# A change to a kernel

A Trainium2 kernel in raw Bass. Each change is traced through the code before it is run; then its result is given, and at the end why.

## The inputs

From the reference program:

~~~python
D_MODEL = 1024
BATCH = 1
SEQ = 256
DEPTH = 1
EPS = 1e-6
A_GROUPS = 8
A_GROUP_DIM = D_MODEL // A_GROUPS
A_WIDTH = A_GROUPS * A_GROUP_DIM
CHUNK = 128
B_HEADS = 8
B_HEAD_DIM = D_MODEL // 16
B_V_DIM = 2 * B_HEAD_DIM
QK_WIDTH = B_HEADS * 2 * B_HEAD_DIM
B_WIDTH = B_HEADS * B_V_DIM
Q_BLOCK = 128
IN_COLS = 2 * A_WIDTH + 2 * QK_WIDTH + B_WIDTH
N_GROUPS = 4
EXPERTS_PER_GROUP = 8
N_EXPERTS = N_GROUPS * EXPERTS_PER_GROUP
TOP_K = 2
D_EXPERT = D_MODEL // 4
MOE_BLOCK = 128
DEPTH_2 = 2
GRID_W = 64
CTX_LEN = 256
HEAD_DIM = 64
ATTN_W = D_MODEL // 2
N_Q_HEADS = ATTN_W // HEAD_DIM
N_KV_HEADS = N_Q_HEADS // 4
Q_PER_KV = N_Q_HEADS // N_KV_HEADS
KV_W = N_KV_HEADS * HEAD_DIM
POOL_W = D_MODEL // 4
POOL_WINDOWS = (2, 4, 8, 16)
N_POOL_GROUPS = len(POOL_WINDOWS)
POOL_GROUP_W = POOL_W // N_POOL_GROUPS
FFT_W = D_MODEL // 4
N_FFT_GROUPS = 4
FFT_GROUP_W = FFT_W // N_FFT_GROUPS
MIX_W = ATTN_W + POOL_W + FFT_W
IN_W = ATTN_W + 2 * KV_W + POOL_W + FFT_W
def setup_inputs(seed=0):
    out = dict(first_inputs(seed))
    for name, value in second_inputs(seed + 1).items():
        if name != "x":
            out[name + "_2"] = value
    return out
def setup_inputs(seed=0):
    import zlib
    import numpy as np
    out = dict(_drawn_inputs(seed))
    spreads = {}
    factors = {'v_norm_g': 14.325,
     'b_s': 8.96,
     'q_norm_g': 4.628,
     'k_norm_g': 3.259,
     'lambda_k1': 8.0,
     'lambda_q2': 8.0,
     'sub_norm_g': 12.29,
     'b_gate': 3.435,
     'b_rg': 31.397,
     'b_re': 17.588,
     'ctx_2': 4.879,
     'ada_b_2': 18.107,
     'q_gain_2': 40.918,
     'k_gain_2': 37.606,
     'pool_scale_2': 28.456,
     'norm2_g': 3.868,
     'c_ctx_2': 3.094,
     'ffn1_w_gu_2': 3.885,
     'ffn1_w_down_2': 3.96,
     'fft_w_2': 3.798,
     'ffn2_w_gu_2': 3.929,
     'ffn2_w_down_2': 3.912}
    for name, (base, spread) in spreads.items():
        noise = np.random.default_rng([zlib.crc32(name.encode()), seed]).standard_normal(out[name].shape)
        drawn = base * np.exp(spread * noise) if base else spread * noise
        out[name] = __import__('jax').numpy.asarray(drawn.astype(out[name].dtype))
    for name, factor in factors.items():
        out[name] = (out[name] * factor).astype(out[name].dtype)
    return out
~~~

## The kernel

This version passes the check below. Parts that the changes do not touch are left out, as marked.

~~~python
import math
from collections import Counter
from contextlib import ExitStack, contextmanager
from concourse import mybir
F32 = mybir.dt.float32
F32R = mybir.dt.float32r
ACT = mybir.ActivationFunctionType
ALU = mybir.AluOpType
AX = mybir.AxisListType.X
P = 128
D = 1024
KT = D // P
S = 256
TB = S // P
EPS = 1e-6
HEADS = 8
LAM_INIT = 0.8 - 0.6
N_GROUPS, PER_GROUP = 4, 8
N_EXPERTS = N_GROUPS * PER_GROUP
FE = D // 4
LAYERS = 2
D_FF = ((8 * D // 3 + 127) // 128) * 128
FT_HALF = D_FF // P // 2
N_MOD = 9
MODT = N_MOD * KT
HD = 64
BIG = 1e30
RAW_SLOTS = 4
HI_SLOTS = 2
CHUNK = 2048
SPLIT = CHUNK
N1, N2, BG, VG, CV, PS, FG, SN, QN, KN, QG2, KG2, N_COLS = 0, 8, 16, 32, 40, 56, 60, 68, 69, 70, 71, 73, 75
IDENT, MEAN_D, MEAN_P, MEAN_HD, ROT, DUP0, DUP1, DFT_C, DFT_S, N_MATS = range(10)
MOE_ORDER = [("w1", 0), ("w3", 0), ("w1", 1), ("w3", 1), ("w2", 0), ("w1", 2), ("w3", 2), ("w2", 1),
             ("w1", 3), ("w3", 3), ("w2", 2), ("w2", 3)]
class Tally:
    def __init__(self, eng):
        self.eng, self.n, self.turn, self.per = eng, Counter(), None, {}
        self.pos = self.used = 0
    def at(self, key, back=0):
        v = self.n[key] - back
        if self.turn is not None and self.per.get(key):
            v = self.turn * self.per[key] + v
        return v
    def next(self, key, by=1):
        self.n[key] += by
        return self.at(key)
    @contextmanager
    def loop(self, turns, per):
        before = Counter(self.n)
        with self.eng.Fori(0, turns) as i:
            self.turn, self.per = i, per
            yield i
        self.turn = None
        grown = {k: v - before[k] for k, v in self.n.items() if v != before[k]}
        assert grown == {k: v for k, v in per.items() if v}, (grown, per)
        for k, v in grown.items():
            self.n[k] += v * (turns - 1)
    def take(self):
        s = self.pos % RAW_SLOTS
        self.pos += 1
        self.next(f"fill{s}")
        return s
    def use(self):
        s = self.used % RAW_SLOTS
        self.used += 1
        return s, self.next(f"used{s}")
def ring_counts(pos, chunks, *kinds):
    out = Counter()
    for i in range(chunks):
        for kind in kinds:
            out[f"{kind}{(pos + i) % RAW_SLOTS}"] += 1
    return out
def build(nc, a, out, comb_rows):
    ctx = ExitStack()
    with ctx:
        def sem(name):
            return ctx.enter_context(nc.semaphore(name))
        base = 16512
        cursor = [base]
        def sb(name, shape, dt=F32):
            n = 4
            for d in shape[1:]:
                n *= d
            h = nc.alloc_sbuf_tensor_at(name, shape, dt, offset=cursor[0])
            cursor[0] += (n + 31) // 32 * 32
            return h
        XC = sb("XC", [P, KT, 2 * S])
        hH, hL = (sb(n, [P, KT, 2 * S], F32R) for n in ("hH", "hL"))
        raw_at = cursor[0]
        RAW = [sb(f"RAW{i}", [P, CHUNK]) for i in range(RAW_SLOTS)]
        LO = [nc.alloc_sbuf_tensor_at(f"LO{i}", [P, CHUNK], F32R, offset=raw_at + 4 * CHUNK * i)
              for i in range(RAW_SLOTS)]
        HI = [sb(f"HI{i}", [P, CHUNK], F32R) for i in range(HI_SLOTS)]
        T = [sb(f"T{i}", [P, 512]) for i in range(6)]
        SQ = T[4:6]
        R = [sb(f"R{i}", [P, 512]) for i in range(2)]
        MATS = sb("MATS", [P, N_MATS, P])
        WR = sb("WR", [P, KT, N_GROUPS + N_EXPERTS])
        BR = sb("BR", [P, N_GROUPS + N_EXPERTS])
        PT = sb("PT", [P, N_COLS])
        ADB = sb("ADB", [P, LAYERS, MODT])
        MOD = sb("MOD", [P, LAYERS, MODT, 2])
        CS = sb("CS", [P, KT, 2])
        GQ = sb("GQ", [P, 2])
        ZERO = sb("ZERO", [P, 512])
        DESC = sb("DESC", [P, N_GROUPS + PER_GROUP])
        SM, SM2 = sb("SM", [P, 32]), sb("SM2", [P, 32])
        union = cursor[0]
        def at(kb, name, shape, dt=F32):
            return nc.alloc_sbuf_tensor_at(name, shape, dt, offset=union + 1024 * kb)
        QK = at(0, "QK", [P, 2 * HEADS, S])
        MH, ML = at(0, "MH", [P, KT, S], F32R), at(8, "ML", [P, KT, S], F32R)
        VB = at(16, "VB", [P, TB, D])
        ZB = at(24, "ZB", [P, KT, S])
        VA = at(32, "VA", [P, TB, D])
        WST = at(40, "WST", [P, KT, P])
        BSB = at(44, "BSB", [P, KT, P])
        YAH, YAL = at(48, "YAH", [P, KT, S], F32R), at(56, "YAL", [P, KT, S], F32R)
        YBH, YBL = at(64, "YBH", [P, KT, S], F32R), at(72, "YBL", [P, KT, S], F32R)
        XS = at(48, "XS", [P, 2, TB, D])
        WS = at(64, "WS", [P, KT, P])
        PA = at(68, "PA", [N_COLS, P])
        PB = at(69, "PB", [MODT, LAYERS, P])
        HF1 = at(72, "HF1", [P, KT, S])
        ND = at(80, "ND", [P, TB, S])
        LV = at(82, "LV", [P, 4, HD])
        CB = at(0, "CB", [P, N_EXPERTS, S])
        HIDH = [at(32 + 4 * i, f"HIDH{i}", [P, 2, S], F32R) for i in range(2)]
        HIDL = [at(34 + 4 * i, f"HIDL{i}", [P, 2, S], F32R) for i in range(2)]
        HF2 = at(40, "HF2", [P, KT, S])
        RT = at(48, "RT", [P, 12, 2 * 36])
        CT = at(52, "CT", [N_EXPERTS, S])
        aH, aL = at(0, "aH", [P, FT_HALF, 2 * S], F32R), at(22, "aL", [P, FT_HALF, 2 * S], F32R)
        HF = at(45, "HF", [P, KT, 2 * S])
        OUTB = at(0, "OUTB", [P, TB, D])
        XH, XL = at(0, "XH", [P, KT, 2 * S], F32R), at(16, "XL", [P, KT, 2 * S], F32R)
        QQ = at(32, "QQ", [P, 5, 2 * S])
        KD = at(42, "KD", [P, 2, 2 * S])
        VD = at(46, "VD", [P, 2 * TB, 2, 2, HD])
        AB = at(58, "AB", [P, 2 * S])
        PF = at(50, "PF", [P, 2 * TB, 2, S])
        POOL = at(61, "POOL", [P, 4, TB, S])
        DFT = at(69, "DFT", [P, 2, TB, S])
        TRIG = at(73, "TRIG", [P, 2, S])
        PWB = at(75, "PWB", [P, LAYERS, 2, P])
        FW = at(77, "FW", [P, LAYERS, 2, S])
        assert union + 1024 * 83 <= nc.sbuf_usable_end, (union + 1024 * 83 - nc.sbuf_usable_end)
        B = [ctx.enter_context(nc.psum_tensor(f"B{i}", [P, 512], F32)) for i in range(8)]
# ... lines 150 to 165 left out
        E = {n: sem(n) for n in names}
        dma_total = Counter()
        def mat(i):
            return MATS[:, i, :]
        def bank2(b):
            return B[b][:].rearrange("p (a n) -> p a n", a=2)
        def pair(x, j):
            return x[:, 2 * j:2 * j + 2, :].rearrange("p a n -> p (a n)")
        def attention_units(l):
            units = [(h, P * i, 0, 2 * S) for h in range(8) for i in range(TB)]
            if l + 1 < LAYERS:
                units += [(h, S + P * i, S, S) for h in range(8) for i in range(TB)]
            return units
        def bc(x, dim, shape):
            return x.unsqueeze(dim).to_broadcast(shape)
        block = ctx.enter_context(nc.Block())
        @block.sync
        def _(sp):
            t = Tally(sp)
            def chunk(first, second, words):
                s = t.take()
                if t.turn is not None or t.n[f"fill{s}"] > 1:
                    sp.wait_ge(slot_used[s], t.at(f"fill{s}", 1))
                h0 = words[0]
                sp.dma_start(RAW[s][:, 0:h0].rearrange("p (k n) -> p k n", n=first.shape[-1]), first)\
                    .then_inc(raw_loaded[s], 16)
                sp.dma_start(RAW[s][:, h0:h0 + words[1]].rearrange("p (k n) -> p k n", n=second.shape[-1]), second)\
                    .then_inc(raw_loaded[s], 16)
            def columns(w, c0):
                v = w.rearrange("(k p) n -> p k n", p=P)
                chunk(v[:, 0:4, c0:c0 + 256], v[:, 4:8, c0:c0 + 256], (1024, 1024))
            def ada(l):
                v = a["ada_w_2"][l].rearrange("(k p) (i n) -> p k i n", p=P, n=256)
                with t.loop(MODT // 8, ring_counts(t.pos, 4, "fill")) as i:
                    for c in range(4):
                        chunk(v[:, 0:4, i * 4 + c, :], v[:, 4:8, i * 4 + c, :], (1024, 1024))
            def ffn(l, gu, down):
                g = a[gu][l].rearrange("(k p) (t h n) -> p k t h n", p=P, t=2, h=2)
                w = a[down][l].rearrange("(h k p) n -> p h k n", p=P, h=2)
                with t.loop(2, ring_counts(t.pos, FT_HALF + KT, "fill")) as half:
                    for j in range(FT_HALF):
                        chunk(g[:, :, 0, half, j * P:(j + 1) * P], g[:, :, 1, half, j * P:(j + 1) * P], (1024, 1024))
                    for m in range(KT):
                        chunk(w[:, half, 0:6, m * P:(m + 1) * P], w[:, half, 6:11, m * P:(m + 1) * P], (768, 640))
                    t.pos += 1
            x_v = a["x"][0].rearrange("(b p) d -> p b d", p=P)
            c_v = a["ctx_2"][0].rearrange("(b p) d -> p b d", p=P)
            sp.dma_start(XS[:, 0], x_v).then_inc(E["x_loaded"], 16)
            sp.dma_start(XS[:, 1], c_v).then_inc(E["x_loaded"], 16)
            sp.dma_start(WS[:], a["w_s"][0].rearrange("g t s -> t g s")).then_inc(E["ws_loaded"], 16)
            for l in range(LAYERS):
# ... lines 217 to 258 left out
            def flat(x):
                while len(x.shape) > 1:
                    x = x.rearrange("a b c -> (a b) c") if len(x.shape) == 3 else x.rearrange("a b -> (a b)")
                return x
# ... lines 263 to 311 left out
        def _(ve):
            t = Tally(ve)
            V = nc.vector
            def link(ins):
                ins.then_inc(E["vec_step"], 1)
                ve.wait_ge(E["vec_step"], t.next("vec_step"))
            def got(name):
                ve.wait_ge(E[name], t.next(name))
            def products():
                s, n = t.use()
                ve.wait_ge(slot_used[s], n)
            def prep(words=CHUNK):
                s = t.take()
                ve.wait_ge(hi_done[s], t.next(f"split{s}"))
                V.tensor_tensor(LO[s][:, :words], RAW[s][:, :words], HI[s % HI_SLOTS][:, :words].bitcast(F32),
                                ALU.subtract).then_inc(lo_done[s], 1)
            def split(hi, lo, x, done):
                link(V.tensor_copy(hi, x))
                V.tensor_tensor(lo, x, hi.bitcast(F32), ALU.subtract).then_inc(E[done], 1)
            def rstd(mean, r):
                V.tensor_scalar(r, mean, EPS, None, ALU.add).then_inc(E["var_ready"], 1)
                got("std_ready")
                link(V.reciprocal(r, r))
            V.memset(ZERO[:], 0.0)
            got("params_done")
            V.tensor_copy(PT[:], B[0][:, 0:N_COLS])
            for l in range(LAYERS):
                ins = V.tensor_copy(ADB[:, l, :], B[0][:, P + l * P:P + l * P + MODT])
            link(ins)
            V.tensor_scalar(GQ[:, 0:1], PT[:, QN:QN + 1], HD ** -0.5, None, ALU.mult)
            V.tensor_scalar(GQ[:, 1:2], PT[:, SN:SN + 1], 1.0 - LAM_INIT, None, ALU.mult).then_inc(E["params_ready"], 1)
            ve.wait_ge(E["misc_loaded"], dma_total["misc"])
            lv = LV[:].rearrange("p (a b) d -> p a b d", b=2)
            prod = T[1][:, 0:2 * HD].rearrange("p (a d) -> p a d", a=2)
            link(V.tensor_tensor(prod, lv[:, :, 0, :], lv[:, :, 1, :], ALU.mult))
            V.tensor_reduce(SM[:, 0:2], prod, AX, ALU.add).then_inc(E["lam_sums"], 1)
            got("lam_exps")
            link(V.tensor_tensor(SM[:, 4:5], SM[:, 3:4], SM[:, 2:3], ALU.subtract))
            link(V.tensor_scalar(SM[:, 5:6], SM[:, 4:5], -LAM_INIT, None, ALU.add))
            neg_lam = SM[:, 5:6]
            for l in range(LAYERS):
                mod = MOD[:, l].rearrange("p (i m) v -> p i m v", m=8)
                bias = ADB[:, l].rearrange("p (i m) -> p i m", m=8)
                with t.loop(MODT // 8, {**ring_counts(t.used, 4, "used"), "mod_read": 0}) as i:
                    for _ in range(3):
                        t.use()
                    products()
                    V.tensor_tensor(mod[:, i, :, :], B[3][:, 0:16].rearrange("p (m v) -> p m v", v=2),
                                    bc(bias[:, i, :], 2, [P, 8, 2]), ALU.add).then_inc(E["mod_read"], 1)
                ve.wait_ge(E["mod_read"], MODT // 8 * (l + 1))
                for k in (1, 4, 7):
                    m = MOD[:, l, k * KT:(k + 1) * KT, :]
                    ins = V.tensor_scalar(m, m, 1.0, None, ALU.add)
                for k in (2, 8):
                    m = MOD[:, l, k * KT:(k + 1) * KT, :]
                    ins = V.tensor_scalar(m, m, 0.5, None, ALU.mult)
                link(ins)
            prep()
            def norm_first(hf, gain):
                got("stats_done")
                rstd(B[0][:, 0:S], R[0][:, :S])
                for k in range(KT):
                    link(V.scalar_tensor_tensor(hf[:, k, :], XC[:, k, 0:S], PT[:, gain + k:gain + k + 1], R[0][:, :S],
                                                ALU.mult, ALU.mult))
                    split(hH[:, k, 0:S], hL[:, k, 0:S], hf[:, k, :], "h_ready")
# ... lines 377 to 387 left out
            SC = [T[0][:, 0:2 * P].rearrange("p (c n) -> p c n", c=2), T[1][:].rearrange("p (c n) -> p c n", c=2)]
            ss = SM[:, 8:24].rearrange("p (b g) -> p b g", b=TB)
            for h in range(HEADS):
                for i in range(TB):
# ... lines 392 to 394 left out
                    for c in range(2):
                        V.scalar_tensor_tensor(SC[i][:, c, :], ND[:, i, 0:nk], 2.0 ** -(h + 1), B[6 * i + c][:, 0:nk],
                                               ALU.mult, ALU.add).then_inc(E["sc_read"], 1)
                        t.next("sc_read")
                    ve.wait_ge(E["sc_read"], t.at("sc_read"))
                    link(V.tensor_reduce(mx, SC[i], AX, ALU.max))
                    V.tensor_scalar(nm, mx, -1.0, None, ALU.mult).then_inc(E["max_ready"], 1)
                prep()
                for i in range(TB):
# ... lines 404 to 410 left out
                if h < 4:
# ... lines 412 to 421 left out
                    else:
# ... lines 423 to 431 left out
                        for g in range(KT):
# ... lines 433 to 438 left out
                            if g % 2:
                                ins.then_inc(E["zb_ready"], 1)
                        ve.wait_ge(E["zb_ready"], KT // 2)
                else:
                    j = h - 4
                    products()
                    V.tensor_tensor(T[2][:], B[4 + h % 2][:], pair(ZB, j), ALU.mult).then_inc(E["ya_ready"], 1)
                    ve.wait_ge(E["ya_ready"], 2 * j + 1)
                    split(pair(YAH, j), pair(YAL, j), T[2][:], "ya_ready")
            for j in range(4):
# ... lines 449 to 452 left out
            for j in range(4):
# ... lines 454 to 458 left out
                for n in range(2):
# ... lines 460 to 462 left out
                    V.tensor_tensor(T[4 + n][:], B[b + 2 + n][:], gates[n][:], ALU.mult).then_inc(E["up_read"], 1)
                ve.wait_ge(E["up_read"], 2 * (j + 1))
                link(V.tensor_tensor(T[4][:], T[4][:], T[5][:], ALU.add))
                split(pair(MH, j), pair(ML, j), T[4][:], "merged_ready")
# ... lines 467 to 473 left out
            NR = N_GROUPS + N_EXPERTS
            def rt(i, *dims):
                n = 1
                for d in dims:
                    n *= d
                x = RT[:, i, 0:TB * n].rearrange("p (b n) -> p b n", b=TB)
                return x.rearrange("p b (g j) -> p b g j", g=dims[0]) if len(dims) == 2 else x
            def last(x, n):
                return x.to_broadcast([P, TB, n])
            logits = rt(0, NR)
            V.tensor_tensor(logits, B[1][:, 0:TB * NR].rearrange("p (b n) -> p b n", b=TB), bc(BR[:], 1, [P, TB, NR]),
                            ALU.add).then_inc(E["logits_read"], 1)
            ve.wait_ge(E["logits_read"], 1)
            gl = logits[:, :, 0:N_GROUPS]
            el = logits[:, :, N_GROUPS:].rearrange("p b (g j) -> p b g j", g=N_GROUPS)
            m, s4, gate, kmax = (SM2[:, 8 + 2 * i:10 + 2 * i].unsqueeze(2) for i in range(4))
            def first_max(x, is_max, n, desc, key):
                link(V.tensor_tensor(key, is_max, bc(desc, 1, [P, TB, n]), ALU.mult))
                link(V.tensor_reduce(kmax, key, AX, ALU.max))
                link(V.tensor_tensor(x, key, last(kmax, n), ALU.is_equal))
            d4, e4, oh4, key4 = rt(1, 4), rt(2, 4), rt(3, 4), rt(4, 4)
            link(V.tensor_reduce(m, gl, AX, ALU.max))
            V.tensor_tensor(d4, gl, last(m, 4), ALU.subtract).then_inc(E["top_ready"], 1)
            ve.wait_ge(E["top_ready"], 1)
            link(V.tensor_scalar(key4, d4, 0.0, None, ALU.is_ge))
            first_max(oh4, key4, 4, DESC[:, 0:N_GROUPS], key4)
# ... lines 500 to 511 left out
            V.tensor_reduce(m, rest, AX, ALU.max).then_inc(E["m2_ready"], 1)
            ve.wait_ge(E["m2_ready"], 1)
            link(V.tensor_tensor(key8, rest, last(m, 8), ALU.is_equal))
            first_max(oh2, key8, 8, DESC[:, N_GROUPS:], key8)
# ... lines 516 to 528 left out
            V.tensor_copy(CT[:], B[2][0:N_EXPERTS, 0:S]).then_inc(E["combT_ready"], 1)
            ve.wait_ge(E["comb_loaded"], 16)
            cb = CB[:].rearrange("p (i e) n -> p i e n", e=4)
            with t.loop(N_EXPERTS // 4, {**ring_counts(t.used, 12, "used", "fill", "split"), "silu_ready": 4, "gated": 4,
                                         "vec_step": 8}) as i:
                for which, e in MOE_ORDER:
# ... lines 535 to 539 left out
                    got("silu_ready")
                    V.tensor_tensor(T[2 + e % 2][:], B[2 * (e % 2) + 1][:], T[e % 2][:], ALU.mult).then_inc(E["gated"], 1)
                    got("gated")
                    x = T[2 + e % 2][:].rearrange("p (f n) -> p f n", f=2)
# ... lines 544 to 551 left out
            def norm(n):
                got("stats_done")
                rstd(B[0][:, 0:n], R[0][:, :n])
                for k in range(KT + 1):
                    if k < KT:
                        V.tensor_tensor(HF[:, k, :n], XC[:, k, :n], R[0][:, :n], ALU.mult).then_inc(E["xn_ready"], 1)
                    if k >= 1:
                        got("hf_ready")
                        split(hH[:, k - 1, :n], hL[:, k - 1, :n], HF[:, k - 1, :n], "h_ready")
            def residual(l, gate, m, b, n):
                for v in range(n // S):
                    x = XC[:, m, v * S:(v + 1) * S]
                    ins = V.scalar_tensor_tensor(x, B[b][:, v * S:(v + 1) * S], MOD[:, l, gate * KT + m, v:v + 1], x,
                                                 ALU.mult, ALU.add)
                ins.then_inc(E["x_ready"], 1)
            def ffn(l, gate, n, lead):
                counts = {**ring_counts(t.used, FT_HALF + KT, "used", "fill", "split"), "silu_ready": FT_HALF,
                          "gated": FT_HALF, "vec_step": FT_HALF}
                with t.loop(2, counts):
                    if not lead:
                        prep()
                    for j in range(FT_HALF):
                        prep(CHUNK if j + 1 < FT_HALF else FT_HALF * P)
                        products()
                        got("silu_ready")
                        V.tensor_tensor(T[2 + j % 2][:, :n], B[2 * (j % 2) + 1][:, :n], T[j % 2][:, :n], ALU.mult)\
                            .then_inc(E["gated"], 1)
                        got("gated")
                        split(aH[:, j, :n], aL[:, j, :n], T[2 + j % 2][:, :n], "hid_ready")
                    for m in range(KT):
                        if m + 1 < KT:
                            prep(FT_HALF * P)
                        else:
                            t.pos += 1
                            if lead:
                                prep()
                        products()
                        residual(l, gate, m, 4 + m % 4, n)
                    t.used += 1
            def mix_split(x, m, p0, np_, c0, n):
                got("mix_hi")
                V.tensor_tensor(XL[p0:p0 + np_, m, c0:c0 + n], x, XH[p0:p0 + np_, m, c0:c0 + n].bitcast(F32),
                                ALU.subtract).then_inc(E["mix_ready"], 1)
            def mixers(l):
# ... lines 596 to 599 left out
                if l == 0:
                    ve.wait_ge(E["mix_consts_loaded"], dma_total["mix"])
                for i in range(6):
                    if i < 5:
# ... lines 604 to 625 left out
                for u in range(len(units) + 2):
                    if u < len(units):
# ... lines 628 to 630 left out
                        link(V.tensor_reduce(mx, B[u % 2][:, :nk], AX, ALU.max))
                        V.tensor_scalar(nm, mx, -(HD ** -0.5), None, ALU.mult).then_inc(E["max_ready"], 1)
                    if 1 <= u <= len(units):
                        h, q0, k0, nk = units[u - 1]
# ... lines 635 to 637 left out
                        e = T[(u - 1) % 2][:, :nk]
                        V.tensor_scalar(e, e, ri, None, ALU.mult).then_inc(E["prob_ready"], 1)
                    if u >= 2:
                        h, q0, k0, nk = units[u - 2]
# ... lines 642 to 664 left out
        def _(act):
            t = Tally(act)
            A = nc.scalar
            def got(name):
                act.wait_ge(E[name], t.next(name))
            def products():
                s, n = t.use()
                act.wait_ge(slot_used[s], n)
            def prep(words=CHUNK):
                s = t.take()
                before = (s + HI_SLOTS) % RAW_SLOTS
                act.wait_ge(raw_loaded[s], t.at(f"fill{s}") * 32)
                if t.n[f"fill{before}"]:
                    act.wait_ge(slot_used[before], t.at(f"fill{before}"))
                A.activation(HI[s % HI_SLOTS][:, :words], RAW[s][:, :words], ACT.Copy).then_inc(hi_done[s], 1)
            def root(r):
                got("var_ready")
                A.activation(r, r, ACT.Sqrt).then_inc(E["std_ready"], 1)
            def squares(n, fresh):
                for k in range(KT):
                    fresh(k)
                    if k >= 2:
                        got("sq_used")
                    A.activation(SQ[k % 2][:, :n], XC[:, k, :n], ACT.Square).then_inc(E["sq_ready"], 1)
                root(R[0][:, :n])
            for j in range(8):
                got("x_done")
                v, c = j // 4, j % 4
                A.activation(XC[:, 2 * c:2 * c + 2, v * S:(v + 1) * S], bank2((j + 1) % 8), ACT.Copy)\
                    .then_inc(E["x_copied"], 1)
            got("params_ready")
            A.activation(CS[:].rearrange("p k v -> p v k"), PT[:, CV:CV + 2 * KT].rearrange("p (v k) -> p v k", v=2),
                         ACT.Silu).then_inc(E["cs_ready"], 1)
            for i in range(2):
                got("ws_done")
                A.activation(WST[:, 4 * i:4 * i + 4, :].rearrange("p g t -> p (g t)"), B[1 + i][:], ACT.Copy)\
                    .then_inc(E["wst_ready"], 1)
            got("lam_sums")
            A.activation(SM[:, 2:4], SM[:, 0:2], ACT.Exp).then_inc(E["lam_exps"], 1)
            for s in range(RAW_SLOTS):
                for kind in ("fill", "used"):
                    t.n[f"{kind}{s}"] += LAYERS * MODT // 2 // RAW_SLOTS
            prep()
            def from_start(k):
                act.wait_ge(E["x_copied"], 8)
            squares(S, from_start)
            for c in range(12):
                prep()
# ... lines 713 to 720 left out
            SC = [T[0][:, 0:2 * P].rearrange("p (c n) -> p c n", c=2), T[1][:].rearrange("p (c n) -> p c n", c=2)]
            def head_out(h):
                got("pv_done")
                A.activation(QK[:, h, :], B[3][:, 0:S], ACT.Copy).then_inc(E["o_ready"], 1)
# ... lines 725 to 769 left out
            def by_pair(k):
                if k % 2 == 0:
                    got("x_ready")
            def by_tile(k):
                got("x_ready")
            squares(S, by_pair)
            def rt(i, n):
                return RT[:, i, 0:TB * n]
# ... lines 778 to 781 left out
            with t.loop(N_EXPERTS // 4, {**ring_counts(t.used, 12, "used", "fill"), "silu_ready": 0, "gated": 4}) as i:
                for which, e in MOE_ORDER:
# ... lines 784 to 790 left out
                    if e >= 2:
                        act.wait_ge(E["gated"], t.at("gated", 1))
                    else:
                        act.wait_ge(E["gated"], t.at("gated", e))
                    A.activation(T[e % 2][:], B[2 * (e % 2)][:], ACT.Silu).then_inc(E["silu_ready"], 1)
            def norm(l, shift, scale, n, fresh):
                squares(n, fresh)
                for k in range(KT):
                    got("xn_ready")
                    for v in range(n // S):
                        h = HF[:, k, v * S:(v + 1) * S]
                        ins = A.activation(h, h, ACT.Identity, bias=MOD[:, l, shift * KT + k, v:v + 1],
                                           scale=MOD[:, l, scale * KT + k, v:v + 1])
                    ins.then_inc(E["hf_ready"], 1)
            def ffn(n, lead):
                counts = {**ring_counts(t.used, FT_HALF + KT, "used", "fill"), "gated": FT_HALF, "gate_done": FT_HALF}
                with t.loop(2, counts):
                    if not lead:
                        prep()
                    for j in range(FT_HALF):
                        prep(CHUNK if j + 1 < FT_HALF else FT_HALF * P)
                        got("gate_done")
                        act.wait_ge(E["gated"], t.at("gated", min(j, 1)))
                        A.activation(T[j % 2][:, :n], B[2 * (j % 2)][:, :n], ACT.Silu).then_inc(E["silu_ready"], 1)
                        t.next("gated")
                        t.use()
                    for m in range(KT):
                        if m + 1 < KT:
                            prep(FT_HALF * P)
                        else:
                            t.pos += 1
                            if lead:
                                prep()
                        t.use()
                    t.used += 1
                t.n["x_ready"] += KT
            def mix_high(x, m, p0, np_, c0, n, **scale):
                A.activation(XH[p0:p0 + np_, m, c0:c0 + n], x, ACT.Copy, **scale).then_inc(E["mix_hi"], 1)
# ... lines 829 to 912 left out
        def _(pe):
# ... lines 914 to 917 left out
            def got(name):
                pe.wait_ge(E[name], t.next(name))
            def claim(b, reader):
                if b in release:
                    name, n = release[b]
                    pe.wait_ge(E[name], n)
                elif t.turn is not None:
                    pe.wait_ge(E[reader], turn_start[reader])
                release[b] = (reader, t.next(reader))
            @contextmanager
            def turns(n, counts, events):
                for name, v in release.values():
                    pe.wait_ge(E[name], v)
                release.clear()
                with t.loop(n, counts) as i:
                    for e in events:
                        turn_start[e] = t.at(e)
                    yield i
                for b, (name, _) in release.items():
                    release[b] = (name, t.n[name])
            def chunk():
                s = t.take()
                pe.wait_ge(lo_done[s], t.next(f"split{s}"))
                return s
            def used(ins, s):
                ins.then_inc(slot_used[s], 1)
            def exact(o, wh, wl, xh, xl, first=True, last=True, **more):
                mm(o, wh, xh, start=first, stop=False, **more)
                mm(o, wh, xl, start=False, stop=False, **more)
                return mm(o, wl, xh, start=False, stop=last, **more)
            def slot(s, **dims):
                v = "p (k n) -> p k n"
                return HI[s % HI_SLOTS][:].rearrange(v, **dims), LO[s][:].rearrange(v, **dims)
            def features(s, col, o, xh, xl, n, wait=None):
                wh, wl = slot(s, k=KT)
                for k in range(KT):
                    if wait:
                        wait(k)
                    ins = exact(o, wh[:, k, col:col + P], wl[:, k, col:col + P], xh[:, k, :n], xl[:, k, :n],
                                k == 0, k == KT - 1)
                return ins
            def tokens(s, block, o, col=0, w=256):
                wh, wl = slot(s, k=KT)
                rows = slice(P * block, P * (block + 1))
                for k in range(KT):
                    ins = exact(o, hH[:, k, rows], hL[:, k, rows], wh[:, k, col:col + w], wl[:, k, col:col + w],
                                k == 0, k == KT - 1)
                return ins
            def mean_of_squares(n, b=0):
                claim(b, "var_ready")
                for k in range(KT):
                    got("sq_ready")
                    ins = mm(B[b][:, :n], mat(MEAN_D), SQ[k % 2][:, :n], start=(k == 0), stop=(k == KT - 1))
                    if k < KT - 2:
                        ins.then_inc(E["sq_used"], 1)
                ins.then_inc(E["stats_done"], 1)
            def stats(m, i, b, n=512):
                claim(b, "var_ready")
                got("sq_ready")
                mm(B[b][:, :n], mat(m), SQ[i % 2][:, :n], start=True, stop=True).then_inc(E["stats_done"], 1)
            def wait_h(k):
                got("h_ready")
            pe.wait_ge(E["mats_loaded"], 16)
            pe.wait_ge(E["rows_loaded"], dma_total["rows"])
            claim(0, "params_ready")
            nc.tensor.transpose(B[0][:, 0:N_COLS], PA[:], mat(IDENT)[0:N_COLS, 0:N_COLS])
            for l in range(LAYERS):
                ins = nc.tensor.transpose(B[0][:, P + l * P:P + l * P + MODT], PB[:, l, :], mat(IDENT)[0:MODT, 0:MODT])
            ins.then_inc(E["params_done"], 1)
            pe.wait_ge(E["x_loaded"], 32)
            for j in range(8):
                v, c = j // 4, j % 4
                b = (j + 1) % 8
                claim(b, "x_copied")
                for m in range(2):
                    for blk in range(TB):
                        ins = nc.tensor.transpose(bank2(b)[:, m, blk * P:(blk + 1) * P],
                                                  XS[:, v, blk, (2 * c + m) * P:(2 * c + m + 1) * P], mat(IDENT))
                ins.then_inc(E["x_done"], 1)
            pe.wait_ge(E["ws_masked"], 1)
            for i in range(2):
                claim(1 + i, "wst_ready")
                for g in range(4):
                    ins = nc.tensor.transpose(B[1 + i][:, g * P:(g + 1) * P], WS[:, 4 * i + g, :], mat(IDENT))
                ins.then_inc(E["ws_done"], 1)
            pe.wait_ge(E["cs_ready"], 1)
            for l in range(LAYERS):
                with turns(MODT // 8, {**ring_counts(t.pos, 4, "fill"), "mod_read": 1}, ["mod_read"]):
                    claim(3, "mod_read")
                    for c in range(4):
                        s = t.take()
                        pe.wait_ge(raw_loaded[s], t.at(f"fill{s}") * 32)
                        w = RAW[s][:].rearrange("p (k n) -> p k n", k=KT)
                        for m in range(2):
                            o = B[3][:, 4 * c + 2 * m:4 * c + 2 * m + 2]
                            for k in range(KT):
                                ins = mm(o, w[:, k, m * P:(m + 1) * P], CS[:, k, :], start=(k == 0), stop=(k == KT - 1))
                        used(ins, s)
            mean_of_squares(S)
            for c in range(12):
                s = chunk()
                b = 4 + c % 2
                claim(b, "sq_ready" if c < 8 else "vb_ready")
                if c < 8:
                    t.n["sq_ready"] -= 1
                    release[b] = ("sq_ready", KT + c + 1)
                    for m in range(2):
                        ins = features(s, m * P, bank2(b)[:, m, :], hH, hL, S, wait_h if c == 0 and m == 0 else None)
                else:
                    for blk in range(TB):
                        ins = tokens(s, blk, bank2(b)[:, blk, :])
                used(ins, s)
                if 1 <= c <= 8:
                    stats(MEAN_HD, c - 1, 2 + (c - 1) % 2)
            pe.wait_ge(E["qk_ready"], 8)
            pe.wait_ge(E["vb_ready"], 4)
            SC = [T[0][:, 0:2 * P].rearrange("p (c n) -> p c n", c=2), T[1][:].rearrange("p (c n) -> p c n", c=2)]
            def head_out(h):
                claim(3, "o_ready")
                got("probT_ready")
                v = VB[:, :, h * P:(h + 1) * P]
                pT = T[3]
                mm(B[3][:, 0:P], v[:, 0, :], pT[:, 0:P], start=True, stop=True)
                mm(B[3][:, P:S], v[:, 0, :], pT[:, P:2 * P], start=True, stop=False)
                mm(B[3][:, P:S], v[:, 1, :], pT[:, 2 * P:3 * P], start=False, stop=True).then_inc(E["pv_done"], 1)
            for h in range(HEADS):
# ... lines 1044 to 1073 left out
                if h == 3:
                    got("va_ready")
                    t.next("var_ready")
                    pe.wait_ge(E["wst_ready"], 2)
                    for g in range(KT):
                        if g % 2 == 0:
# ... lines 1080 to 1088 left out
            for j in range(4):
                b = 4 * (j % 2)
                for n in range(4):
                    s = chunk()
                    claim(b + n, "gate_ready" if n < 2 else "up_read")
                    if j == 0 and n == 2:
                        pe.wait_ge(E["ya_ready"], 8)
                    if j == 0 and n == 3:
                        pe.wait_ge(E["yb_ready"], 4)
                    xh, xl = ((hH, hL), (hH, hL), (YAH, YAL), (YBH, YBL))[n]
                    for m in range(2):
                        ins = features(s, m * P, bank2(b + n)[:, m, :], xh, xl, S)
                    used(ins, s)
            pe.wait_ge(E["merged_ready"], 4)
            for j in range(4):
                s = chunk()
# ... lines 1105 to 1112 left out
            NR = N_GROUPS + N_EXPERTS
# ... lines 1114 to 1124 left out
            zeros = ZERO[:]
            pe.wait_ge(E["mod_read"], 1)
            for b in range(4, 8):
                claim(b, "x_ready")
# ... lines 1129 to 1152 left out
            def ffn(n):
                counts = {**ring_counts(t.pos, FT_HALF + KT, "fill", "split"), "silu_ready": FT_HALF, "gated": FT_HALF,
                          "hid_ready": FT_HALF, "x_ready": KT}
                with turns(2, counts, ["silu_ready", "gated", "x_ready"]):
                    for j in range(FT_HALF):
                        s = chunk()
                        wh, wl = slot(s, k=2 * KT)
                        for which in range(2):
                            b = 2 * (j % 2) + which
                            claim(b, ("silu_ready", "gated")[which])
                            for k in range(KT):
                                ins = exact(B[b][:, :n], wh[:, which * KT + k, :], wl[:, which * KT + k, :], hH[:, k, :n],
                                            hL[:, k, :n], k == 0, k == KT - 1)
                            if which == 0:
                                ins.then_inc(E["gate_done"], 1)
                        used(ins, s)
                    for m in range(KT):
                        s = chunk()
                        b = 4 + m % 4
                        claim(b, "x_ready")
                        wh = HI[s % HI_SLOTS][:, :FT_HALF * P].rearrange("p (k n) -> p k n", n=P)
                        wl = LO[s][:, :FT_HALF * P].rearrange("p (k n) -> p k n", n=P)
                        for k in range(FT_HALF):
                            if m == 0:
                                got("hid_ready")
                            ins = exact(B[b][:, :n], wh[:, k, :], wl[:, k, :], aH[:, k, :n], aL[:, k, :n], k == 0,
                                        k == FT_HALF - 1)
                        used(ins, s)
                    t.pos += 1
            def mixers(l):
# ... lines 1183 to 1203 left out
                for i in range(6):
                    if i < 5:
                        stats(MEAN_HD, i, 2 + i % 2, n if i < 4 else 2 * S)
                    if i >= 1:
                        got("qn_ready")
                        claim(4 + (i - 1) % 2, "q_ready")
                        mm(B[4 + (i - 1) % 2][:, :S], mat(ROT), QQ[:, i - 1, 0:S], start=True, stop=True)\
                            .then_inc(E["rot_done"], 1)
                pe.wait_ge(E["q_ready"], 5 * (l + 1))
                for kv in range(2):
                    claim(6 + kv, "kd_ready")
                    mm(B[6 + kv][:], mat(DUP0 + kv), QQ[:, 4, :], start=True, stop=True).then_inc(E["dup_done"], 1)
                pe.wait_ge(E["pf_ready"], t.n["pf_ready"])
                if l == 0:
                    pe.wait_ge(E["mix_consts_loaded"], dma_total["mix"])
                for p in range(2):
                    for s in range(sets):
# ... lines 1221 to 1225 left out
                        ins.then_inc(E["pool_done"], 1)
                    pe.wait_ge(E["pm_ready"], t.n["pm_ready"])
                    claim(7, "mix_ready")
                    mm(B[7][:, :n], PWB[:, l, p, :], T[4][:, :n], start=True, stop=True).then_inc(E["pwb_done"], 1)
                for p in range(2):
                    for s in range(sets):
# ... lines 1232 to 1236 left out
                        ins.then_inc(E["fftab_done"], 1)
                        pe.wait_ge(E["ab_ready"], t.n["ab_ready"])
                        claim(7, "ft_ready")
                        mm(B[7][:, :S], mat(DFT_C), AB[:, 0:S], start=True, stop=False)
                        mm(B[7][:, :S], mat(DFT_S), AB[:, S:2 * S], start=False, stop=True).then_inc(E["fft_done"], 1)
                pe.wait_ge(E["ft_ready"], t.n["ft_ready"])
                for d in range(2):
                    claim(6 + d, "mix_ready")
                    for p in range(2):
                        ins = mm(B[6 + d][:, :n], FW[:, l, p, d * P:(d + 1) * P], T[2 + p][:, :n], start=(p == 0), stop=(p == 1))
                    ins.then_inc(E["yf_done"], 1)
                pe.wait_ge(E["kd_ready"], t.n["kd_ready"])
                pe.wait_ge(E["v_ready"], l + 1)
                if l == 0:
# ... lines 1251 to 1286 left out
            def norm(n):
                mean_of_squares(n)
                for k in range(KT):
                    got("h_ready")
# ... lines 1291 to 1307 left out
INPUTS = ("x norm1_g w_in v_norm_g w_s b_s q_norm_g k_norm_g lambda_q1 lambda_k1 lambda_q2 lambda_k2 sub_norm_g w_up_a "
# ... lines 1309 to 1353 left out
def kernel(**inputs):
# ... lines 1355 to 1360 left out
    handles = {n[3:]: nc.dram_tensor(n, v.shape, F32, kind="ExternalInput").ap() for n, v in given.items()}
    out = nc.dram_tensor("out", (1, S, D), F32, kind="ExternalOutput").ap()
    comb_rows = nc.dram_tensor("comb_rows", (N_EXPERTS, S), F32, kind="Internal").ap()
# ... lines 1364 to 1367 left out
~~~

## The check

Each version is built for the chip and then run in the instruction-level simulator with its race detector on. The run must end, and the outputs must be finite and agree with the reference within bounds. A version can fail by a data race, a semaphore race, a deadlock, NaN or inf, wrong values, a read of memory that it has not written, or a refusal by the build. The simulator fills memory that was never written with NaN and refuses most reads of bytes that still belong to an earlier tile. The race detector takes semaphore waits and drains, with what follows from them, as order. Queue order serves between TensorE's matmuls and transposes, except in the row-tile case below; on another engine it does not order a compute instruction's write after an earlier compute instruction's read, whatever the distance. It also counts as data races, when nothing orders them, two engines on one PSUM bank and 32-partition quadrant, reads included; two matmuls from different row tiles of one tiling mode into one bank and quadrant; and two Pool instructions in which different Q7 cores both read or both write the same 16 partitions, the cores being counted from each operand's start partition. A wait on an engine's compute instruction covers its earlier compute instructions. Most reads of SBUF or PSUM bytes last written under another tensor's name are refused, padding included.

## Change 1, to the kernel above

~~~diff
--- before.py
+++ after.py
@@ -33,9 +33,10 @@
 IDENT, MEAN_D, MEAN_P, MEAN_HD, ROT, DUP0, DUP1, DFT_C, DFT_S, N_MATS = range(10)
 MOE_ORDER = [("w1", 0), ("w3", 0), ("w1", 1), ("w3", 1), ("w2", 0), ("w1", 2), ("w3", 2), ("w2", 1),
              ("w1", 3), ("w3", 3), ("w2", 2), ("w2", 3)]
+START = {"gated": 1, "mod_read": 1, "silu_ready": 1}
 class Tally:
     def __init__(self, eng):
-        self.eng, self.n, self.turn, self.per = eng, Counter(), None, {}
+        self.eng, self.n, self.turn, self.per = eng, Counter(START), None, {}
         self.pos = self.used = 0
     def at(self, key, back=0):
         v = self.n[key] - back
@@ -184,7 +185,7 @@
             t = Tally(sp)
             def chunk(first, second, words):
                 s = t.take()
-                if t.turn is not None or t.n[f"fill{s}"] > 1:
+                if t.n[f"fill{s}"] > 1:
                     sp.wait_ge(slot_used[s], t.at(f"fill{s}", 1))
                 h0 = words[0]
                 sp.dma_start(RAW[s][:, 0:h0].rearrange("p (k n) -> p k n", n=first.shape[-1]), first)\
@@ -196,9 +197,13 @@
                 chunk(v[:, 0:4, c0:c0 + 256], v[:, 4:8, c0:c0 + 256], (1024, 1024))
             def ada(l):
                 v = a["ada_w_2"][l].rearrange("(k p) (i n) -> p k i n", p=P, n=256)
-                with t.loop(MODT // 8, ring_counts(t.pos, 4, "fill")) as i:
+                peeled = 1 if l == 0 else 0
+                for c in range(4 * peeled):
+                    chunk(v[:, 0:4, c, :], v[:, 4:8, c, :], (1024, 1024))
+                with t.loop(MODT // 8 - peeled, ring_counts(t.pos, 4, "fill")) as i:
                     for c in range(4):
-                        chunk(v[:, 0:4, i * 4 + c, :], v[:, 4:8, i * 4 + c, :], (1024, 1024))
+                        at_ = (i + peeled) * 4 + c
+                        chunk(v[:, 0:4, at_, :], v[:, 4:8, at_, :], (1024, 1024))
             def ffn(l, gu, down):
                 g = a[gu][l].rearrange("(k p) (t h n) -> p k t h n", p=P, t=2, h=2)
                 w = a[down][l].rearrange("(h k p) n -> p h k n", p=P, h=2)
@@ -332,7 +337,8 @@
                 V.tensor_scalar(r, mean, EPS, None, ALU.add).then_inc(E["var_ready"], 1)
                 got("std_ready")
                 link(V.reciprocal(r, r))
-            V.memset(ZERO[:], 0.0)
+            V.memset(ZERO[:, 0:256], 0.0).then_inc(E["gated"], START["gated"])
+            V.memset(ZERO[:, 256:512], 0.0).then_inc(E["mod_read"], START["mod_read"])
             got("params_done")
             V.tensor_copy(PT[:], B[0][:, 0:N_COLS])
             for l in range(LAYERS):
@@ -358,7 +364,7 @@
                     products()
                     V.tensor_tensor(mod[:, i, :, :], B[3][:, 0:16].rearrange("p (m v) -> p m v", v=2),
                                     bc(bias[:, i, :], 2, [P, 8, 2]), ALU.add).then_inc(E["mod_read"], 1)
-                ve.wait_ge(E["mod_read"], MODT // 8 * (l + 1))
+                ve.wait_ge(E["mod_read"], START["mod_read"] + MODT // 8 * (l + 1))
                 for k in (1, 4, 7):
                     m = MOD[:, l, k * KT:(k + 1) * KT, :]
                     ins = V.tensor_scalar(m, m, 1.0, None, ALU.add)
@@ -693,8 +699,8 @@
                 A.activation(XC[:, 2 * c:2 * c + 2, v * S:(v + 1) * S], bank2((j + 1) % 8), ACT.Copy)\
                     .then_inc(E["x_copied"], 1)
             got("params_ready")
-            A.activation(CS[:].rearrange("p k v -> p v k"), PT[:, CV:CV + 2 * KT].rearrange("p (v k) -> p v k", v=2),
-                         ACT.Silu).then_inc(E["cs_ready"], 1)
+            for v, done in enumerate(("silu_ready", "cs_ready")):
+                A.activation(CS[:, :, v], PT[:, CV + v * KT:CV + (v + 1) * KT], ACT.Silu).then_inc(E[done], 1)
             for i in range(2):
                 got("ws_done")
                 A.activation(WST[:, 4 * i:4 * i + 4, :].rearrange("p g t -> p (g t)"), B[1 + i][:], ACT.Copy)\
@@ -1000,6 +1006,7 @@
                 for g in range(4):
                     ins = nc.tensor.transpose(B[1 + i][:, g * P:(g + 1) * P], WS[:, 4 * i + g, :], mat(IDENT))
                 ins.then_inc(E["ws_done"], 1)
+            pe.wait_ge(E["silu_ready"], 1)
             pe.wait_ge(E["cs_ready"], 1)
             for l in range(LAYERS):
                 with turns(MODT // 8, {**ring_counts(t.pos, 4, "fill"), "mod_read": 1}, ["mod_read"]):
~~~

### Trace

1. The hunks in order.
 - `START = {"gated": 1, "mod_read": 1, "silu_ready": 1}`, and each engine's `Tally` begins with `Counter(START)`: three semaphores are expected one higher everywhere.
 - sync `chunk`: the clause `t.turn is not None or` goes, so the `slot_used[s]` wait depends on `t.n` alone.
 - sync `ada`: for `l == 0` the first four chunks (slots 0 to 3) move ahead of the loop; the loop has 8 turns, index `(i + peeled) * 4 + c`.
 - Vector: the memset of `ZERO` is cut into columns 0:256 (increments `gated`) and 256:512 (increments `mod_read`).
 - Vector: the wait after the modulation loop gains `START["mod_read"]`.
 - Scalar: the Silu into `CS` becomes two, v = 0 signalling `silu_ready`, v = 1 `cs_ready`.
 - Tensor: a wait `silu_ready >= 1` is added before `cs_ready >= 1`.

2. `Tally`. Does a starting value of 1 upset `loop`? `before = Counter(self.n)` copies the 1, and `grown` holds only keys with `v != before[k]`, as differences. A key that starts at 1 and does not move is absent from `grown`. The assertion against `per` is unaffected, and `at` gives `turn * per + v` with the 1 carried in `v`. Each `Tally` makes its own `Counter(START)`, so no counter is shared between engines. Closed by the difference in `grown`.

3. `chunk` and `ada` on sync. MODT = 72, so MODT // 8 = 9 turns, 36 chunks of 256 columns per layer.
 - Layer 0, peeled: `take` gives slots 0, 1, 2, 3, each `fill` = 1. The test `> 1` is false, so there is no wait. These are the first DMAs into RAW[0..3] if nothing in the left-out lines before `ada` takes a slot; formerly the wait in turn 0 was for 0, which is the same.
 - Layer 0, loop turn 0: `fill` = 2, the wait is emitted with `t.at("fill", 1)` = 0 * 1 + 2 - 1 = 1. The tensor queue's first `used(ins, s)` per slot gives 1. Turn 4 waits for 5, turn 7 for 8.
 - After the loop, `fill` = 2 + 1 * 7 = 9. The per-turn table `ring_counts(4, 4, "fill")` gives one per slot, which agrees with growth.
 - Layer 1: `peeled` = 0, the body gives `fill` = 10, turn 0 waits for 9, turn 8 for 17. Total 18 at the end.
 - The scalar queue's constant `LAYERS * MODT // 2 // RAW_SLOTS` = 2 * 72 // 2 // 4 = 18. They agree.

4. Is any loop left without its wait by the lost clause? The condition is evaluated once, as the body is built. In `ada(0)`'s loop `fill` is 2, in later loops 10 or more, so the wait is always emitted. Without the peel, the body would have been built at `fill` = 1 and every turn after the first could overwrite unread slots; the peel is what closes that.

5. Indices. Turn 7 of layer 0: (7 + 1) * 4 + 3 = 35, the last of 36; turn 0: 4. Peeled chunks take 0 to 3. Layer 1 takes 0 to 35. `v[:, 0:4, c, :]` drops the same dimension as the register index did, shape [128, 4, 256], words 1024. The index expression adds an integer to the loop value before the multiply; the old one multiplied and then added, so both operations are used on it already. The tensor and vector queues keep nine turns; nothing in the printed code ties the turn counts of two queues together except semaphore values, which match step 3. Each slot's two DMAs raise `raw_loaded[s]` by 32 per fill, and the reader waits for `t.at(f"fill{s}") * 32`, a full count; the next fill waits for `slot_used`, itself behind that full count, so fills do not mix on the semaphore. The Trainium skill's DMA page warns that only the full count means landed data, and this keeps to it.

6. `mod_read`. Increments: 1 by the second memset, then 9 per layer.
 - Tensor loop, layer 0: `turn_start["mod_read"] = t.at("mod_read")` = i + 1. Bank 3 is not in `release` (`turns` clears it), so `claim(3, "mod_read")` waits for i + 1. Turn 0: 1, met by the memset. Turn 4: 5, memset plus four reads of B[3]. Turn 8: 9, eight reads. Each is exactly the previous turn's read, as it must be for bank 3.
 - After: `release[3] = ("mod_read", 1 + 9)` = 10. Layer 1 begins by waiting for 10, its turns wait for 10 + i, and it leaves 19. The total raised is 1 + 18 = 19. No wait is past the maximum.
 - Vector: `START["mod_read"] + 9 * (l + 1)` = 10, then 19. Had it stayed 9 and 18, the last modulation write could be outstanding at the in-place multiply by 0.5 for k = 8; the hunk covers it.
 - `mod_read: 0` in the vector loop's table: the vector tally never advances it, and `grown` omits it. Consistent.

7. `pe.wait_ge(E["mod_read"], 1)` before `zeros` is read stays at 1. Is ZERO then written? The value 1 now comes from the second memset, on the queue that ran the first one earlier, and a wait on an engine's compute instruction covers its earlier compute instructions. Both halves are therefore complete. The tensor queue had also waited for 10 and more by then.

8. `gated`. The first memset makes it 1. Vector: the first `got("gated")` now waits for 2, the first real product. Tensor: `claim(b, "gated")` sets `release` from `t.next`, base 1, and `turn_start` from `t.at`. Scalar, expert loop: the wait for `t.at("gated", e)` is relative; turn 0, e = 0 waits for 1, at once true; e = 2 goes back one from the running count, requiring product e = 0 of T[0]. Scalar `ffn` at j = 0 waits for all earlier products, at j >= 1 one back. All relative, so the shift by one cancels.

9. `silu_ready`. Its first increment is the v = 0 Silu. The vector queue's first `got("silu_ready")` waits for 2, that is, the first expert's Silu; the tensor queue's claims start from 1. The scalar queue is the sole printed incrementer and raises it in order, so no second source can satisfy a wait.

10. `CS`. `CS[:, :, v]` is [128, 8] with element step 2; `PT[:, CV + v * KT:...]` is columns 40:48 and 48:56. The old pattern put column 40 + 8v + k at (k, v), the same. Together the two cover all 16 elements, on disjoint bytes. fp32 SBUF operands on the scalar engine are legal. The tensor queue waits for both signals before `CS[:, k, :]`; `params_ready` still precedes both reads of PT.

11. Left out: parts of sync, GpSimd, vector, scalar, tensor and `mixers`. An absolute wait there on `gated`, `silu_ready` or `mod_read` would be one short, but nothing printed shows one, and no guess is made.

12. Weighing. No printed fault remains. The riskiest new access is the unguarded first fill with its loop successor, closed by `sp.wait_ge(slot_used[s], t.at(f"fill{s}", 1))` giving 1 in turn 0; next is bank 3, closed by `turn_start` of i + 1. The forecast is a pass, with the left-out lines as the remaining doubt.

Verdict before the run: it passes the check (chance of passing: 84 in 100).

### Result

The version passed the check.

## Why change 1 passed

A near version failed with a data race:

~~~text
PsumBankConflict: PSUM bank conflict (core 0): DVE READ(B3) and the earlier PE WRITE(B3) both use PSUM bank 3, partitions 0-31, and nothing orders them: the earlier instruction is PE instruction #117 and engine DVE is only synchronized with PE instructions through #107.
Prior Instruction I-6486 :  PE Matmult out=[dt.float32@B3_set+2:[[512, 128], [1, 2]]] in=[dt.float32@CS_76_set+2:[[16, 128], [1, 2]], dt.float32@RAW0_52_set+384:[[2048, 128], [1, 128]]] start_tensor_calc=False stop_tensor_calc=False tile_size=(128, 128) tile_position=(0, 0) 
[cut]
~~~

From that version to this one:

~~~diff
--- before.py
+++ after.py
@@ -37,5 +37,5 @@
 class Tally:
     def __init__(self, eng):
-        self.eng, self.n, self.turn, self.per = eng, Counter(), None, {}
+        self.eng, self.n, self.turn, self.per = eng, Counter(START), None, {}
         self.pos = self.used = 0
     def at(self, key, back=0):
~~~

The likeliest break was `mod_read`: its 1 now comes from a memset, not from a read of B[3]. `Counter(START)` puts the same 1 into the tensor queue's tally. So `turn_start[e] = t.at(e)` is i + 1 in turn i of layer 0, and `claim(3, "mod_read")` waits for the memset plus i reads of B[3], exactly the earlier turns.

The near version kept the memset increment but counted from `Counter()`. Turn 1 then waited for 1, which the memset alone meets, so PE could write bank 3 before the Vector read of turn 0. Its message shows this: the prior Matmult writes B3 at +2 from RAW0 at +384, which is c = 0, m = 1, k = 1, a turn's first chunk, and DVE is synchronized only through PE #107 against #117. The turn is not printed; turn 1 is likely.

The Vector wait shifts equally: it adds `START["mod_read"]`, giving 10 and 19. The literal `pe.wait_ge(E["mod_read"], 1)` before `zeros` does not shift and need not, since it guards `ZERO`, which both memsets have written by then. The lost sync clause is covered by peeling, since the loop body is built at `fill` = 2.

The deciding rule, no two engines on one PSUM bank and quadrant unordered, stands in the message; the Trainium skill's PSUM page calls the collision a hardware error. What a chip would do here was not run.

The trace in hindsight. Step 6 decided it: waits of 1, 5 and 9 in turns 0, 4 and 8, 10 + i in layer 1, and 19 raised in all, recounted and correct. It names the waits whose shortfall broke the near version, though step 12 ranks the first fills above bank 3. Step 8's account of the expert loop rests partly on left-out lines, where the Scalar tally advances `gated`. Step 11 left open an absolute wait in unseen lines; the pass settles that none breaks this run.

To carry over. When a semaphore gets an extra early increment, check that every engine's count of it, and every literal wait on it that guards what the later increments signal, starts from the same offset; a wait one short can let the next PSUM write overtake a read.
